# A change to a kernel

A Trainium2 kernel in raw Bass. Each change is traced through the code before it is run; then its result is given, and at the end why.

## The inputs

From the reference program:

~~~python
D_MODEL = 1024
BATCH = 1
SEQ = 128
DEPTH = 2
DEC_BATCH = 1
DEC_SEQ = 512
PAST_LEN = 128
GRID_W = 64
NORM_EPS = 1e-6
M_HEADS = 4
M_DH = 128
M_W = M_HEADS * M_DH
M_CHUNK = 64
G_HEADS = 4
G_DH = 128
G_W = G_HEADS * G_DH
G_CHUNK = 64
CONV_K = 5
A_HEADS = 8
A_KV = 2
A_DH = 64
A_GROUP = A_HEADS // A_KV
A_QW = A_HEADS * A_DH
A_KW = A_KV * A_DH
WINDOW = 128
A_BLOCK = 128
W_LEN = A_BLOCK + 2 * WINDOW
A_SCALE = A_DH ** -0.5
ROPE_BASE = 10000.0
P_HEADS = 8
P_NKEYS = 128
P_EXPERTS = P_NKEYS * P_NKEYS
P_DQ = 256
P_TOPK = 16
P_TOKBLOCK = 128
IN_SPLITS = (M_W, M_W, M_W, 2 * M_HEADS, 2 * M_HEADS, M_W,
             3 * G_W, 2 * G_HEADS, 2 * G_HEADS, G_W,
             A_QW, A_KW, A_KW, 3 * D_MODEL)
N_IN = sum(IN_SPLITS)
kernel_name = "hybrid_mlstm_gdn_swa_peer_diffusion_step"
F32 = jnp.float32
~~~

The reference program's inputs, by name, type and shape:

~~~text
x_prompt: float32 [1, 128, 1024]
x_sample: float32 [1, 512, 1024]
state_mlstm_C: float32 [1, 2, 2, 4, 128, 128]
state_mlstm_n: float32 [1, 2, 2, 4, 128]
state_mlstm_m: float32 [1, 2, 2, 4]
state_gdn_S: float32 [1, 2, 2, 4, 128, 128]
cache_attn_k: float32 [1, 2, 128, 2, 64]
cache_attn_v: float32 [1, 2, 128, 2, 64]
c: float32 [1, 1024]
c_ctx: float32 [1024]
ada_w: float32 [2, 1024, 6144]
ada_b: float32 [2, 6144]
norm1_g: float32 [2, 1024]
norm2_g: float32 [2, 1024]
w_in: float32 [2, 1024, 7968]
m_ig_b: float32 [2, 2, 4]
m_fg_b: float32 [2, 2, 4]
m_norm_g: float32 [2, 512]
g_conv_w: float32 [2, 5, 1536]
g_A_log: float32 [2, 2, 4]
g_dt_bias: float32 [2, 2, 4]
g_norm_g: float32 [2, 128]
a_qnorm_g: float32 [2, 64]
a_knorm_g: float32 [2, 64]
a_sink: float32 [2, 8]
w_br_m: float32 [2, 512, 1024]
w_br_g: float32 [2, 512, 1024]
w_br_a: float32 [2, 512, 1024]
w_out: float32 [2, 1024, 1024]
p_wq: float32 [2, 1024, 2048]
p_keys: float32 [2, 8, 2, 128, 128]
p_u: float32 [2, 16384, 1024]
p_v: float32 [2, 16384, 1024]
~~~

## The kernel

This version passes the check below. Parts that the changes do not touch are left out, as marked.

~~~python
import math
import numpy as np
import concourse.bass as bass
from concourse import mybir
from contextlib import ExitStack, contextmanager
P = 128
DM = 1024
KD = DM // P
DEPTH = 2
NT = 5
TOK = NT * P
NH = 4
# ... lines 13 to 20 left out
PH, PK, PTOP = 8, 128, 16
# ... lines 22 to 71 left out
    before = np.where(col >= row, 0.0, -BIG)
    after = np.where(col <= row, 0.0, -BIG)
# ... lines 74 to 78 left out
def program(nc, A, outs, scratch):
# ... lines 80 to 86 left out
    mm = nc.tensor.matmul
    tr = nc.tensor.transpose
    ds = bass.ds
    V, S, G = nc.vector, nc.scalar, nc.gpsimd
    y_prompt, y_sample, new_C, new_n, new_m, new_S, new_k, new_v = outs
    modd = scratch["mod"]
# ... lines 93 to 95 left out
    with top:
        def sb(scope, name, shape, dt=f32):
            return scope.enter_context(nc.sbuf_tensor(name, shape, dt))
        def sem(name):
            s = stage_scope[-1].enter_context(nc.semaphore(name))
            stage_sems.append(s)
            return s
# ... lines 103 to 111 left out
                    def _(pool):
                        pool.dma_reset()
                        for s in stage_sems:
                            pool.sem_clear(s)
                stage_scope.pop()
        pb = [top.enter_context(nc.psum_tensor(f"pb{i}", [P, 512], f32)) for i in range(8)]
        x = sb(top, "x", [P, NT, DM])
        ident = sb(top, "identity", [P, P])[:, :]
        CON_AT, CON_END = COFF["ones"][0], COFF["resetF"][0]
        condT = sb(top, "condT", [P, KD, 2])
# ... lines 122 to 126 left out
        def dram_cols(w, l, o, n):
            return w[l, :, o:o + n].rearrange("(k p) n -> p k n", p=P)
        chain_sem, chain_at = {}, {}
        def chain(name, eng):
            if name not in chain_sem:
                chain_sem[name], chain_at[name] = sem(f"{name}_chain"), 0
            def link(ins):
                chain_at[name] += 1
                ins.then_inc(chain_sem[name], 1)
                eng.wait_ge(chain_sem[name], chain_at[name])
            return link
        with stage():
            s_con = sem("constants_in")
            s_x = sem("x_in")
            s_cd = sem("cond_in")
            s_sil = sem("cond_done")
            s_lb = sem("base_cleared")
            with nc.Block() as block:
                @block.sync
                def _(sp):
                    sp.dma_start(ident[:, :], A["consts"][:, COFF["ident"][0]:COFF["ident"][0] + P]).then_inc(s_con, 16)
                    sp.dma_start(x[:, 0, :], A["x_prompt"][0, :, :]).then_inc(s_x, 16)
                    sp.dma_start(x[:, 1:NT, :], A["x_sample"][0, :, :].rearrange("(t p) d -> p t d", p=P)).then_inc(s_x, 16)
                    sp.wait_ge(s_con, 16)
                    sp.wait_ge(s_x, 32)
                @block.vector
                def _(dve):
                    V.memset(lbase[:, :], 0.0).then_inc(s_lb, 1)
                    dve.wait_ge(s_lb, 1)
                @block.scalar
                def _(act):
                    act.dma_start(condT[:, :, 0], A["c_ctx"].rearrange("(k p) -> p k", p=P), allow_slow_non_contiguous=True).then_inc(s_cd, 16)
                    act.dma_start(condT[:, :, 1], A["c"][0, :].rearrange("(k p) -> p k", p=P), allow_slow_non_contiguous=True).then_inc(s_cd, 16)
                    act.wait_ge(s_cd, 32)
                    S.activation(condT[:, :, :], condT[:, :, :], ACT.Silu).then_inc(s_sil, 1)
        hT = hS = con = ones = lev = levT = sel = yT = alpha = betar = cols = decbc = None
        def layer(l):
            nonlocal hT, hS, con, ones, lev, levT, sel, yT, alpha, betar, cols, decbc
            with stage():
                stage_modulation(l)
            with ExitStack() as mix:
                con = sb(mix, "con", [P, CON_END - CON_AT])
                ones = K("ones")
                lev, levT = K("lev").rearrange("p (j s) -> p j s", j=7), K("levT").rearrange("p (j s) -> p j s", j=7)
                sel = K("sel").rearrange("p (h s) -> p h s", h=4)
                hS = [sb(mix, f"hS_{n}", [P, KD, TOK], f32r) for n in ("hi", "lo")]
                yT = {}
                alpha = sb(mix, "alpha", [P, TOK])
                betar = sb(mix, "betar", [P, TOK])
                cols = sb(mix, "cols", [P, NT, 4, 16])
                decbc = sb(mix, "decbc", [P, NT, 16])
                with ExitStack() as exact:
                    hT = sb(exact, "hT", [P, KD, TOK])
                    with stage():
                        con_in = sem("con_in")
                        def load_constants(sp):
                            sp.dma_start(con[:, :], A["consts"][:, CON_AT:CON_END]).then_inc(con_in, 16)
                            sp.wait_ge(con_in, 16)
                        stage_norm(0, ahead=load_constants)
                    with stage():
                        stage_rows(l)
                for b, build in enumerate((stage_mlstm, stage_deltanet, stage_attention)):
                    yT[b] = sb(mix, f"yT{b}", [P, 4, TOK])
                    with stage():
                        build(l)
                with stage():
                    stage_merge(l)
            stage_peer(l)
        def product(out, lhs, rhs, n_k):
            for k in range(n_k):
                mm(out, lhs(0, k), rhs(0, k), start=(k == 0), stop=False)
                mm(out, lhs(0, k), rhs(1, k), start=False, stop=False)
# ... lines 199 to 269 stand in the diff
            with ExitStack() as st:
                AB = sb(st, f"modAB{which}", [P, 2, 2, DM])
                junk = sb(st, f"nrm_junk{which}", [P, 2, DM])
                h = h_keep if h_keep is not None else sb(st, "h", [P, NT, DM])
                ss = sb(st, f"nrm_ss{which}", [P, 3, 8])
                with nc.Block() as block:
                    @block.sync
                    def _(sp):
                        for j, part in enumerate((3 * which + 1, 3 * which)):
                            for g in range(2):
                                sp.dma_start(AB[:, j, g, :], modd[g:g + 1, part * DM:(part + 1) * DM].to_broadcast([P, DM])).then_inc(s_in, 16)
                        if ahead:
                            ahead(sp)
                    @block.scalar
                    def _(act):
                        for t in range(NT):
                            if t >= 2:
                                act.wait_ge(s_sq, t - 1)
                            S.activation(junk[:, t % 2, :], x[:, t, :], ACT.Square, accum_out=ss[:, 0, t:t + 1]).then_inc(s_sq, 1)
                        act.wait_ge(s_ms, 1)
                        S.activation(ss[:, 1, 0:NT], ss[:, 2, 0:NT], ACT.Sqrt).then_inc(s_rt, 1)
                        for t in range(NT):
                            act.wait_ge(s_tr, 2 * t + 1)
                            S.activation(hT[:, 0:4, t * P:(t + 1) * P], v4(pb[2 * (t % 2)][:, :]), ACT.Copy).then_inc(s_evA, 1)
                    @block.vector
                    def _(dve):
                        dve.wait_ge(s_sq, NT)
                        V.tensor_scalar(ss[:, 2, 0:NT], ss[:, 0, 0:NT], 1.0 / DM, EPS, ALU.mult, ALU.add).then_inc(s_ms, 1)
                        dve.wait_ge(s_rt, 1)
                        V.reciprocal(ss[:, 0, 0:NT], ss[:, 1, 0:NT]).then_inc(s_rs, 1)
                        dve.wait_ge(s_rs, 1)
                        dve.wait_ge(s_in, 64)
                        for t in range(NT + 1):
                            if t < NT:
                                g = min(t, 1)
                                V.scalar_tensor_tensor(out=h[:, t, :], in0=x[:, t, :], scalar=ss[:, 0, t:t + 1], in1=AB[:, 0, g, :],
                                                       op0=ALU.mult, op1=ALU.mult).then_inc(s_mul, 1)
                                dve.wait_ge(s_mul, t + 1)
                                V.tensor_tensor(h[:, t, :], h[:, t, :], AB[:, 1, g, :], ALU.add).then_inc(s_h, 1)
# ... lines 309 to 312 left out
                    def _(pe):
                        for t in range(NT):
                            pe.wait_ge(s_h, t + 1)
                            if t >= 2:
                                pe.wait_ge(s_evA, t - 1)
                                pe.wait_ge(s_evV, t - 1)
                            for j in range(2):
                                for k in range(4):
                                    last = tr(pb[2 * (t % 2) + j][:, k * P:(k + 1) * P], h[:, t, (4 * j + k) * P:(4 * j + k + 1) * P], ident)
                                last.then_inc(s_tr, 1)
        def stage_rows(l):
            (r_w, r_wz, r_wc, r_clr, r_small, r_p1, r_p2, r_absz, r_exp, r_one, r_ln, r_ea, r_sg, r_mm, r_em, r_ai0, r_ai,
             r_wk0, r_wk, r_dsel, r_dec, r_tr, r_col, r_mout, r_hi, r_lo) = [sem("row_" + n) for n in (
# ... lines 326 to 328 left out
            with ExitStack() as st:
                w16 = sb(st, "w16", [P, 2, KD, 16])
                w1 = sb(st, "w1", [P, KD, P])
                w2 = sb(st, "w2", [P, KD, P])
# ... lines 333 to 340 left out
                with nc.Block() as block:
                    @block.sync
                    def _(sp):
                        for j, o in enumerate((O_MI, O_GA)):
                            sp.dma_start(w16[:, j, :, :], dram_cols(A["w_in"], l, o, 16)).then_inc(r_w, 16)
                        for j, n in enumerate(("resetF", "resetB")):
                            sp.dma_start(rst[:, j, :], A["consts"][:, COFF[n][0]:COFF[n][0] + TOK]).then_inc(r_small, 16)
                        sp.wait_ge(r_clr, 1)
                        for q in range(4):
                            d, isg = q // 2, q % 2
                            column = lambda a: a[l, d, :].rearrange("(h o) -> h o", o=1)
                            r = slice(32 * q, 32 * q + 4)
# ... lines 353 to 360 left out
                        for d, (r, e) in enumerate(((0, P - 1), (64, 0))):
# ... lines 362 to 364 left out
                    def _(pool):
# ... lines 366 to 369 left out
                        for q in range(4):
                            d, isg = q // 2, q % 2
                            lo = w16[:, isg, :, 4 * d:4 * d + 4]
                            hi = w16[:, isg, :, 8 + 4 * d:12 + 4 * d]
                            soft, other = (lo, hi) if isg else (hi, lo)
                            G.tensor_copy(w1[:, :, 32 * q:32 * q + 4], soft).then_inc(r_wc, 1)
                            G.tensor_copy(w2[:, :, 32 * q:32 * q + 4], other).then_inc(r_wc, 1)
                        for k in range(KD):
                            pool.wait_ge(r_hi, k + 1)
                            G.tensor_tensor(hS[1][:, k, :], hT[:, k, :], hS[0][:, k, :], ALU.subtract).then_inc(r_lo, 1)
                    @block.tensor
                    def _(pe):
                        pe.wait_ge(r_wc, 8)
                        for j, (w, done) in enumerate(((w1, r_p1), (w2, r_p2))):
                            for i, (o, n) in enumerate(((0, P), (P, TOK - P))):
                                for k in range(KD):
                                    last = mm(pb[2 * j + i][:, 0:n], w[:, k, :], hT[:, k, o:o + n], start=(k == 0), stop=(k == KD - 1))
                                last.then_inc(done, 1)
                        pe.wait_ge(r_dsel, 1)
                        mm(pb[4][:, 0:80], ones, dsel[:, :, :].rearrange("p c r -> p (c r)"), start=True, stop=True).then_inc(r_dec, 1)
# ... lines 390 to 392 left out
                        for t in range(NT):
                            if t >= 2:
                                pe.wait_ge(r_col, t - 1)
                            for j, a in enumerate((AI, WK, EM, SG)):
# ... lines 397 to 399 left out
                    def _(act):
                        for k in range(KD):
                            S.activation(hS[0][:, k, :], hT[:, k, :], ACT.Copy).then_inc(r_hi, 1)
# ... lines 403 to 418 left out
                    def _(dve):
                        link = chain("dve", dve)
# ... lines 421 to 426 left out
                        V.tensor_scalar(Z[:, 0:P], pb[0][:, 0:P], K("sgn"), sc2[:, 0:1], ALU.mult, ALU.add)
                        link(V.tensor_scalar(Z[:, P:TOK], pb[1][:, :], K("sgn"), sc2[:, 0:1], ALU.mult, ALU.add))
                        V.scalar_tensor_tensor(out=e_[:, :], in0=Z[:, :], scalar=-1.0, in1=Z[:, :], op0=ALU.mult, op1=ALU.max).then_inc(r_absz, 1)
                        dve.wait_ge(r_exp, 1)
                        V.tensor_scalar(e_[:, :], e_[:, :], 1.0, None, ALU.add).then_inc(r_one, 1)
                        dve.wait_ge(r_ln, 1)
                        link(V.scalar_tensor_tensor(out=LF[:, :], in0=Z[:, :], scalar=0.0, in1=e_[:, :], op0=ALU.max, op1=ALU.add))
# ... lines 434 to 436 left out
                        for o, n, bank in ((0, P, 2), (P, TOK - P, 3)):
                            link(V.tensor_scalar(LI[:, o:o + n], pb[bank][:, 0:n], small[:, 1:2], K("isM"), ALU.add, ALU.mult))
                        scan = V.tensor_tensor_scan
                        for r, step in ((slice(0, 32), 1), (slice(64, 96), -1)):
                            for o, n, init in ((0, P, 0.0), (P, TOK - P, small[r, 3:4])):
                                a = slice(o, o + n) if step == 1 else slice(o + n - 1, o - 1 if o else None, -1)
                                scan(out=m_[r, a], data0=LF[r, a], data1=LI[r, a], initial=init, op0=ALU.add, op1=ALU.max).then_inc(r_mm, 1)
                        dve.wait_ge(r_mm, 4)
                        link(scan(out=b[0:64, :], data0=rst[0:64, 0, :], data1=LF[0:64, :], initial=0.0, op0=ALU.mult, op1=ALU.add))
                        link(scan(out=b[64:P, ::-1], data0=rst[64:P, 1, ::-1], data1=LF[64:P, ::-1], initial=0.0, op0=ALU.mult, op1=ALU.add))
                        V.tensor_tensor(alpha[:, :], b[:, :], m_[:, :], ALU.subtract)
                        link(V.tensor_tensor(betar[:, :], LI[:, :], b[:, :], ALU.subtract))
# ... lines 449 to 454 left out
                        V.tensor_tensor(seg(AI), seg(alpha), mp[:, 0, :, None].to_broadcast([P, NT, P]), ALU.add).then_inc(r_ai0, 1)
                        V.tensor_tensor(seg(WK), seg(betar), mp[:, 1, :, None].to_broadcast([P, NT, P]), ALU.add).then_inc(r_wk0, 1)
# ... lines 457 to 459 left out
                        V.tensor_tensor(dsel[:, :, :], K("sel16")[:, None, :].to_broadcast([P, NT, 16]),
                                        mp[:, 2, :, None].to_broadcast([P, NT, 16]), ALU.mult).then_inc(r_dsel, 1)
# ... lines 462 to 467 left out
        CW = 256
        def weight_buffers(scope, name, n_raw=3):
            return ([sb(scope, f"{name}_W{i}", [P, KD, CW]) for i in range(n_raw)],
                    [[sb(scope, f"{name}_W{part}{i}", [P, KD, CW], f32r) for part in ("hi", "lo")] for i in range(2)])
        HALVES = ((0, 320), (320, 320))
        def project(name, chunks, jobs, beside=None):
            beside = beside or {}
            in_ = [sem(f"{name}_w_in{i}") for i in range(3)]
            hi, lo, done, evA, evV = [sem(f"{name}_{n}") for n in ("w_hi", "w_lo", "product", "evac_act", "evac_dve")]
            on_act = ["vector" in beside or j[5] in (ACT.Sigmoid, ACT.Silu) or i % 2 == 0 for i, j in enumerate(jobs)]
            act_before = [sum(on_act[:i]) for i in range(len(jobs) + 1)]
            last_job = {j[0]: i for i, j in enumerate(jobs)}
            def run(l, Wb, Ws):
                n_raw = len(Wb)
                with nc.Block() as block:
                    @block.sync
                    def _(sp):
                        if "sync" in beside:
                            beside["sync"](sp)
                        for n, (w, o) in enumerate(chunks):
                            if n >= n_raw:
                                sp.wait_ge(lo, n - n_raw + 1)
                            sp.dma_start(Wb[n % n_raw][:, :, :], dram_cols(w, l, o, CW)).then_inc(in_[n % n_raw], 16)
                    @block.gpsimd
                    def _(pool):
                        if "gpsimd" in beside:
                            beside["gpsimd"](pool)
                        for n in range(len(chunks)):
                            W, (Wh, Wl) = Wb[n % n_raw], Ws[n % 2]
                            pool.wait_ge(hi, n + 1)
                            G.tensor_tensor(Wl[:, :, :], W[:, :, :], Wh[:, :, :], ALU.subtract).then_inc(lo, 1)
                    @block.tensor
                    def _(pe):
                        if "tensor" in beside:
                            beside["tensor"](pe)
                        for i, (n, kind, c, tokens, pieces, func) in enumerate(jobs):
                            pe.wait_ge(lo, n + 1)
# ... lines 505 to 507 left out
                            if kind == "rows":
                                last = product(pb[i % 8][:, 0:CW], lambda a, k: hS[a][:, k, c * P:(c + 1) * P], lambda a, k: Ws[n % 2][a][:, k, :], KD)
                            else:
                                o, w = tokens
                                last = product(pb[i % 8][:, 0:w], lambda a, k: Ws[n % 2][a][:, k, c * P:(c + 1) * P], lambda a, k: hS[a][:, k, o:o + w], KD)
                            last.then_inc(done, 1)
                    @block.scalar
                    def _(act):
                        def weights_hi(n):
# ... lines 517 to 519 left out
                            S.activation(Ws[n % 2][0][:, :, :], Wb[n % n_raw][:, :, :], ACT.Copy).then_inc(hi, 1)
                        weights_hi(0)
                        for i, (n, kind, c, tokens, pieces, func) in enumerate(jobs):
                            if n + 1 < len(chunks) and (i == 0 or jobs[i - 1][0] != n):
                                weights_hi(n + 1)
                            if on_act[i]:
                                act.wait_ge(done, i + 1)
                                for out, a, b in pieces:
                                    src = pb[i % 8][:, a:b] if len(out.shape) == 2 else pb[i % 8][:, a:b].rearrange("p (h s) -> p h s", s=P)
                                    last = S.activation(out, src, ACT.Copy, scale=func) if isinstance(func, float) else S.activation(out, src, func)
# ... lines 530 to 533 left out
                    def _(dve):
                        if "vector" in beside:
                            beside["vector"](dve, evA)
                        for i, (n, kind, c, tokens, pieces, func) in enumerate(jobs):
                            if not on_act[i]:
                                dve.wait_ge(done, i + 1)
                                for out, a, b in pieces:
                                    src = pb[i % 8][:, a:b] if len(out.shape) == 2 else pb[i % 8][:, a:b].rearrange("p (h s) -> p h s", s=P)
                                    last = V.tensor_scalar(out, src, func, None, ALU.mult)
                                last.then_inc(evV, 1)
            return run
        FT, BT = (0, 1, 2, 3, 4), (0, 4, 3, 2, 1)
        def stage_mlstm(l):
            (m_st_in, m_zero, m_kt, m_ktev, m_D, m_KQ, m_dm, m_E, m_S, m_inter, m_is, m_intra, m_num, m_kw, m_upd, m_C, m_out, m_O) = [
                sem("m_" + n) for n in ("state_in", "zeroed", "k_transposed", "k_tokens", "D", "KQ", "masked", "E", "S", "inter",
                                        "inter_scaled", "intra", "num", "k_weighted", "update", "C", "state_out", "O")]
            with ExitStack() as st:
# ... lines 551 to 566 left out
                with ExitStack() as sc:
# ... lines 568 to 578 left out
                    with nc.Block() as block:
                        @block.sync
                        def _(sp):
                            for d in range(2):
                                sp.dma_start(C[1][d][:, :, 0:DH], A["state_mlstm_C"][0, l, d, :, :, :].rearrange("h d e -> d h e")).then_inc(m_st_in, 16)
                                sp.dma_start(C[1][d][:, :, DH], A["state_mlstm_n"][0, l, d, :, :].rearrange("h d -> d h"),
                                             allow_slow_non_contiguous=True).then_inc(m_st_in, 16)
                            sp.wait_ge(m_C, 2)
                            for d in range(2):
                                sp.dma_start(new_C[0, l, d, :, :, :].rearrange("h d e -> d h e"), C[0][d][:, :, 0:DH]).then_inc(m_out, 16)
                                sp.dma_start(new_n[0, l, d, :, :].rearrange("h d -> d h"), C[0][d][:, :, DH],
                                             allow_slow_non_contiguous=True).then_inc(m_out, 16)
                            sp.wait_ge(m_out, 64)
                        @block.gpsimd
                        def _(pool):
                            for d in range(2):
                                G.memset(C[0][d][:, :, :], 0.0)
                            G.memset(v1[:, :, :, DH:DH + 1], 1.0)
                            G.memset(O[:, :, :], 0.0).then_inc(m_zero, 1)
                            for u, (p, d) in enumerate(units):
                                c = tile(d, p)
                                pool.wait_ge(m_ktev, NT)
                                if u >= 2:
                                    pool.wait_ge(m_upd, u - 1)
                                G.tensor_tensor(kw[d][:, :, :], kt[:, c, :, :],
                                                cols[:, c, 1, 8 * d:8 * d + 4, None].to_broadcast([P, 4, DH]), ALU.mult).then_inc(m_kw, 1)
# ... lines 605 to 654 left out
                        def _(act):
                            for t in range(NT):
                                act.wait_ge(m_kt, t + 1)
                                S.activation(kt[:, t, :, :], v4(pb[6 + t % 2][:, :]), ACT.Copy).then_inc(m_ktev, 1)
# ... lines 659 to 672 left out
                        def _(dve):
                            link = chain("dve", dve)
                            for p in range(NT):
                                for d in range(2):
# ... lines 677 to 679 left out
                                    V.tensor_tensor(v4(E[d][:, :]), v4(bD[d][:, :]), mask[:, None, :].to_broadcast([P, 4, P]), ALU.min).then_inc(m_dm, 1)
# ... lines 681 to 710 left out
        def finish_mixer(which, l, O, gate, gain, width):
            s_in, s_gg, s_sq, s_ms, s_rt, s_y, s_tr, s_ev = [sem(f"fin_{n}") for n in (
                "gain_in", "gate_gained", "squared", "mean_square", "root", "gated", "transposed", "evac")]
            with ExitStack() as st:
# ... lines 715 to 718 left out
                with nc.Block() as block:
                    @block.sync
                    def _(sp):
                        sp.dma_start(g[:, :], gain[l, None, :].to_broadcast([P, width])).then_inc(s_in, 16)
                    @block.scalar
                    def _(act):
                        for t in range(NT):
                            S.activation(sq[:, 4 * t:4 * t + 4, :], Oh[:, 4 * t:4 * t + 4, :], ACT.Square).then_inc(s_sq, 1)
                        act.wait_ge(s_ms, 1)
                        S.activation(ms[:, :], ms[:, :], ACT.Sqrt).then_inc(s_rt, 1)
                        for t in range(NT):
                            act.wait_ge(s_tr, t + 1)
                            S.activation(yT[which][:, :, t * P:(t + 1) * P], v4(pb[t % 2][:, :]), ACT.Copy).then_inc(s_ev, 1)
                    @block.vector
                    def _(dve):
# ... lines 734 to 738 left out
                        V.tensor_scalar(ms[:, :], ms[:, :], 1.0 / DH, EPS, ALU.mult, ALU.add).then_inc(s_ms, 1)
# ... lines 740 to 749 left out
                    def _(pool):
                        pool.wait_ge(s_in, 16)
                        for t in range(NT):
                            gt_ = gate[:, t, :]
                            if width == DH:
                                G.tensor_tensor(v4(gt_), v4(gt_), g[:, None, :].to_broadcast([P, 4, DH]), ALU.mult).then_inc(s_gg, 1)
                            else:
                                G.tensor_tensor(gt_, gt_, g[:, :], ALU.mult).then_inc(s_gg, 1)
                    @block.tensor
                    def _(pe):
                        for t in range(NT):
                            pe.wait_ge(s_y, t + 1)
                            if t >= 2:
                                pe.wait_ge(s_ev, t - 1)
                            for h in range(4):
                                last = tr(pb[t % 2][:, h * P:(h + 1) * P], O[:, t, h * P:(h + 1) * P], ident)
                            last.then_inc(s_tr, 1)
        QW, KVW = AH * ADH, AKV * ADH
        NQK = AH + AKV
        def stage_attention(l):
            (a_small, a_ctx, a_sq, a_ms, a_rt, a_nrm, a_rp, a_kv, a_dup, a_trq, a_evq, a_trk, a_evk, a_sc, a_msk, a_nm, a_df, a_ex, a_es, a_pt,
             a_pe, a_pv, a_o, a_ot, a_oe) = [sem("a_" + n) for n in (
# ... lines 772 to 774 left out
            with ExitStack() as st:
# ... lines 776 to 791 left out
                with nc.Block() as block:
                    @block.sync
                    def _(sp):
                        sp.dma_start(gq[:, :], A["a_qnorm_g"][l, None, :].to_broadcast([P, ADH])).then_inc(a_small, 16)
                        sp.dma_start(gk[:, :], A["a_knorm_g"][l, None, :].to_broadcast([P, ADH])).then_inc(a_small, 16)
                        sp.dma_start(sink[:, :], A["a_sink"][l, None, :].to_broadcast([P, AH])).then_inc(a_small, 16)
# ... lines 798 to 807 left out
                    def _(act):
                        for t in range(NT):
                            if t >= 2:
                                act.wait_ge(a_ms, t - 1)
                            S.activation(sq[:, t % 2, :], a[:, t, 0:NQK * ADH], ACT.Square).then_inc(a_sq, 1)
                        act.wait_ge(a_ms, NT + 1)
                        S.activation(ms[:, :, :], ms[:, :, :], ACT.Sqrt).then_inc(a_rt, 1)
                        for t in range(NT):
                            act.wait_ge(a_trq, t + 1)
                            S.activation(qT[:, :, t * P:(t + 1) * P], v4(pb[t % 2][:, :]), ACT.Copy).then_inc(a_evq, 1)
                    @block.vector
                    def _(dve):
                        link = chain("dve", dve)
                        for t in range(NT):
                            dve.wait_ge(a_sq, t + 1)
                            V.tensor_reduce(ms[:, t, :], sq[:, t % 2, :].rearrange("p (h e) -> p h e", h=NQK), AX.X, ALU.add).then_inc(a_ms, 1)
                        dve.wait_ge(a_ms, NT)
                        V.tensor_scalar(ms[:, :, :], ms[:, :, :], 1.0 / ADH, EPS, ALU.mult, ALU.add).then_inc(a_ms, 1)
# ... lines 826 to 828 left out
                        for t in range(NT):
# ... lines 830 to 832 left out
                            V.tensor_tensor(X[:, AH:, :], X[:, AH:, :], gk[:, None, :].to_broadcast([P, AKV, ADH]), ALU.mult).then_inc(a_nrm, 1)
                            dve.wait_ge(a_nrm, t + 1)
                            if t > 0:
# ... lines 836 to 842 left out
                                V.tensor_tensor(a[:, t, 0:NQK * ADH], a[:, t, 0:NQK * ADH], sq[:, t % 2, :], ALU.add).then_inc(a_rp, 1)
# ... lines 844 to 847 left out
                    def _(pool):
                        pool.wait_ge(a_ctx, 32)
                        for t in [NT] + list(range(NT)):
                            if t == 0:
                                pool.wait_ge(a_nrm, 1)
                            elif t < NT:
                                pool.wait_ge(a_rp, t)
                            src = (kc[:, 0, :] if t == NT else a[:, t, QW:QW + KVW]).rearrange("p (g e) -> p g e", g=AKV)
                            for j in range(2):
                                last = G.tensor_copy(kd[:, t, :, j, :], src)
                            last.then_inc(a_dup, 1)
# ... lines 859 to 873 left out
                with ExitStack() as sc_:
# ... lines 875 to 878 left out
                    lo = (0, 1, 1, 2, 3)
                    hi = (0, 2, 3, 4, 4)
# ... lines 881 to 883 left out
                    with nc.Block() as block:
# ... lines 885 to 936 left out
                        def _(dve):
                            link = chain("dve", dve)
                            def mask(t):
# ... lines 940 to 942 left out
                                for h in range(AH):
                                    i = 8 * t + h
                                    dve.wait_ge(a_sc, i + 1)
                                    if t:
                                        V.scalar_tensor_tensor(out=sc[:, b, h, 0:nk[t]], in0=pb[i % 4][:, 0:nk[t]], scalar=A_SCALE,
                                                               in1=amask[:, mask_at[t]:mask_at[t] + nk[t]], op0=ALU.mult, op1=ALU.add).then_inc(a_msk, 1)
# ... lines 949 to 953 left out
                                V.tensor_tensor(mx[:, b, 1, :], sink[:, :], mx[:, b, 0, :], ALU.subtract).then_inc(a_df, 1)
# ... lines 955 to 960 left out
                            for t in range(NT):
# ... lines 962 to 970 left out
                                V.tensor_tensor(Oa[:, b, :].rearrange("p (h e) -> p h e", h=AH), pb[6][:, :].rearrange("p (h e) -> p h e", h=AH),
                                                mx[:, b, 3, :, None].to_broadcast([P, AH, ADH]), ALU.mult).then_inc(a_o, 1)
                            o_evac(NT - 1)
                        @block.scalar
                        def _(act):
                            for t in range(NT):
# ... lines 977 to 983 left out
                                for h in range(AH):
# ... lines 985 to 988 left out
                                    S.activation(pT[:, h % 2, 0:nk[t]], pb[4 + h % 2][:, 0:nk[t]], ACT.Copy).then_inc(a_pe, 1)
# ... lines 990 to 993 left out
        def stage_deltanet(l):
            (g_cw, g_cwt, g_cwe, g_pad, g_eps, g_cv, g_si, g_sq, g_ss, g_sr, g_ri, g_rb, g_nr, g_ktr, g_kte, g_vte,
             g_bai, g_sp) = [sem("g_" + n) for n in (
                "conv_w_in", "conv_w_transposed", "conv_w_evac", "pads_zeroed", "eps_set", "conv", "silu", "squared", "square_sum", "root",
                "inverse_norm", "inverse_norm_spread", "normed", "kv_transposed", "k_evac", "v_evac", "beta_decay", "spread_set")]
            (g_st_in, g_zero, g_D, g_KK, g_dm, g_E, g_QE, g_ket, g_A, g_at, g_atc, g_T, g_atm, g_X, g_Xc, g_Y, g_kb, g_W, g_Wc, g_vn, g_vnc,
             g_in, g_inc, g_it, g_O, g_up, g_S, g_out) = [sem("g_" + n) for n in (
# ... lines 1001 to 1003 left out
            with ExitStack() as st:
# ... lines 1005 to 1013 left out
                with ExitStack() as cst:
# ... lines 1015 to 1029 left out
                    def conv(dve, evac):
# ... lines 1031 to 1035 left out
                        for c in range(CH):
# ... lines 1037 to 1044 left out
                            V.scalar_tensor_tensor(out=y, in0=qkv[:, c, 4:4 + TCONV], scalar=cw[:, c, 4:5], in1=y,
                                                   op0=ALU.mult, op1=ALU.add).then_inc(g_cv, 1)
# ... lines 1047 to 1059 left out
                with ExitStack() as cst:
# ... lines 1061 to 1065 left out
                    with nc.Block() as block:
                        @block.gpsimd
                        def _(pool):
                            link = chain("pool", pool)
                            link(G.memset(coef[:, 0:1], 1.0))
                            link(G.memset(coef[:, 1:2], EPS))
                            link(G.memset(pick[:, :], 0.0))
                            G.memset(coef[0:4, 0:1], float(DH)).then_inc(g_eps, 1)
                            G.memset(coef[0:4, 1:2], DH * EPS).then_inc(g_eps, 1)
                            G.memset(pick[:, 7:8], 1.0).then_inc(g_eps, 1)
                        @block.scalar
                        def _(act):
# ... lines 1078 to 1084 left out
                            S.activation(root[:, P:TOK], pb[1][0:8, :], ACT.Sqrt, scale=coef[:, 0:1], bias=coef[:, 1:2]).then_inc(g_sr, 1)
                            for i in range(NT):
                                act.wait_ge(g_ktr, i + 1)
                                S.activation(vt[:, i, :], pb[6 + i % 2][:, :], ACT.Copy).then_inc(g_vte, 1)
                        @block.vector
                        def _(dve):
                            V.tensor_copy(spread[:, :, :], ident[0:8, 0:8, None].to_broadcast([8, 8, P])).then_inc(g_sp, 1)
                            dve.wait_ge(g_sr, 1)
                            V.reciprocal(root[:, :], root[:, :]).then_inc(g_ri, 1)
                            for c in range(8):
                                dve.wait_ge(g_rb, c + 1)
                                V.tensor_tensor(qkv[:, c, 0:P], qkv[:, c, 0:P], pb[2 + 2 * (c % 2)][:, 0:P], ALU.mult)
                                V.tensor_tensor(qkv[:, c, P:TOK], qkv[:, c, P:TOK], pb[3 + 2 * (c % 2)][:, :], ALU.mult).then_inc(g_nr, 1)
                            for i in range(NT):
                                dve.wait_ge(g_ktr, NT + i + 1)
                                V.tensor_copy(kt[:, i, :], pb[6 + (NT + i) % 2][:, :]).then_inc(g_kte, 1)
                        @block.tensor
                        def _(pe):
                            pe.wait_ge(g_eps, 3)
                            for c in range(8):
                                pe.wait_ge(g_sq, c + 1)
                                mm(pb[0][0:8, 0:P], pick[:, 7 - c:15 - c], sq[:, c % 2, 0:P], start=(c == 0), stop=(c == 7))
                                mm(pb[1][0:8, :], pick[:, 7 - c:15 - c], sq[:, c % 2, P:TOK], start=(c == 0), stop=(c == 7)).then_inc(g_ss, 1)
# ... lines 1108 to 1131 left out
                with ExitStack() as sc:
# ... lines 1133 to 1140 left out
                    with nc.Block() as block:
                        @block.sync
                        def _(sp):
                            for d in both:
                                sp.dma_start(v4(St[1][d][:, :]), A["state_gdn_S"][0, l, d, :, :, :].rearrange("h d e -> d h e")).then_inc(g_st_in, 16)
                            sp.wait_ge(g_S, 2)
                            for d in both:
                                sp.dma_start(new_S[0, l, d, :, :, :].rearrange("h d e -> d h e"), v4(St[0][d][:, :])).then_inc(g_out, 16)
                            sp.wait_ge(g_out, 32)
                        @block.gpsimd
                        def _(pool):
# ... lines 1152 to 1156 left out
                            for p in range(NT):
                                for d in both:
# ... lines 1159 to 1165 left out
                                    G.tensor_tensor(v4(kd[d][:, :]), k3, cols[:, c, 1, r:r + 4, None].to_broadcast([P, 4, DH]), ALU.mult).then_inc(g_kb, 1)
# ... lines 1167 to 1258 left out
                        def _(act):
                            for p in range(NT):
# ... lines 1261 to 1263 left out
                                for d in both:
                                    act.wait_ge(g_at, 2 * p + d + 1)
                                    S.activation(AtW[d][:, :], bk[d][0][:, :], ACT.Copy).then_inc(g_atc, 1)
                                for j in range(1, NLEV):
                                    for d in both:
                                        act.wait_ge(g_X, 12 * p + 2 * (j - 1) + d + 1)
                                        S.activation(EX[d][:, :], bk[d][1][:, :], ACT.Copy).then_inc(g_Xc, 1)
                                for d in both:
                                    u, c, B = 2 * p + d, tile(d, p), bk[d]
                                    act.wait_ge(g_W, u + 1)
                                    S.activation(AtW[d][:, :], B[1][:, :], ACT.Copy, scale=-1.0).then_inc(g_Wc, 1)
# ... lines 1275 to 1283 left out
                        def _(dve):
                            link = chain("dve", dve)
                            for p in range(NT):
# ... lines 1287 to 1302 left out
                                for d in both:
# ... lines 1304 to 1309 left out
                                    V.tensor_tensor(v4(Tt[d][:, :]), bc(ident), v4(Tt[d][:, :]), ALU.subtract).then_inc(g_T, 1)
                                for j in range(1, NLEV):
                                    for d in both:
# ... lines 1313 to 1316 left out
                                        V.tensor_tensor(Tt[d][:, :], Tt[d][:, :], B[3][:, :], ALU.subtract).then_inc(g_T, 1)
# ... lines 1318 to 1321 left out
                                for d in both:
# ... lines 1323 to 1328 left out
                                    V.tensor_tensor(O[:, c, :], O[:, c, :], it[d][:, :], ALU.add).then_inc(g_O, 1)
# ... lines 1330 to 1343 left out
        def stage_merge(l):
            e_w, e_wb = [[sem(f"e_{n}{i}") for i in range(2)] for n in ("gate_w_in", "branch_w_in")]
            (e_hi, e_lo, e_gt, e_g, e_b, e_sg, e_pr, e_ad, e_tr, e_mhi, e_mlo, e_o, e_om, e_x) = [sem("e_" + n) for n in (
# ... lines 1347 to 1349 left out
            with ExitStack() as st:
                mg = sb(st, "mg", [P, NT, DM])
                Wg = [sb(st, f"e_Wg{i}", [P, KD, CW]) for i in range(2)]
                Ws = [[sb(st, f"e_W{part}{i}", [P, KD, CW], f32r) for part in ("hi", "lo")] for i in range(2)]
# ... lines 1354 to 1359 left out
                with nc.Block() as block:
                    @block.sync
                    def _(sp):
                        for n in range(NG3 + QB):
                            if n >= 2:
                                sp.wait_ge(e_lo, n - 1)
                            if n < NG3:
                                sp.dma_start(Wg[n % 2][:, :, :], dram_cols(A["w_in"], l, O_GATE + CW * n, CW)).then_inc(e_w[n % 2], 16)
# ... lines 1368 to 1370 left out
                            else:
                                sp.dma_start(Wg[n % 2][:, :, :], dram_cols(A["w_out"], l, CW * (n - NG3), CW)).then_inc(e_w[n % 2], 16)
                            if n == 1:
                                for g in range(2):
                                    sp.dma_start(gt[:, g, :], modd[g:g + 1, 2 * DM:3 * DM].to_broadcast([P, DM])).then_inc(e_gt, 16)
# ... lines 1376 to 1378 left out
                    def _(pe):
                        for n in range(NG3):
                            pe.wait_ge(e_lo, n + 1)
                            pe.wait_ge(e_wb[n % 2], 16 * (n // 2 + 1))
                            for t in range(NT):
# ... lines 1384 to 1387 left out
                                product(pb[2 * (i % 2)][:, 0:CW], lambda a, k: hS[a][:, k, ts], lambda a, k: Ws[n % 2][a][:, k, :], KD).then_inc(e_g, 1)
# ... lines 1389 to 1484 left out
        NG = NT * PH
        def stage_experts(l, h2, Wq, kT, vb, wq_in, keys_in):
# ... lines 1487 to 1492 left out
            with ExitStack() as st:
# ... lines 1494 to 1515 left out
                with nc.Block() as block:
                    @block.sync
                    def _(sp):
                        sp.dma_start(gt[:, :], modd[0:1, 5 * DM:6 * DM].to_broadcast([P, DM])).then_inc(x_gt, 16)
                        sp.dma_start(iota[:, :], A["consts"][:, COFF["iota16"][0]:COFF["iota16"][0] + 16]).then_inc(x_iota, 16)
                        sp.wait_ge(x_add, 2)
                        sp.dma_start(gt[:, :], modd[1:2, 5 * DM:6 * DM].to_broadcast([P, DM])).then_inc(x_gt, 16)
# ... lines 1523 to 1540 left out
                    def _(dve):
                        link = chain("dve", dve)
                        def route(i):
# ... lines 1544 to 1546 left out
                            rows = [sc[:, i % 3, c, :] for c in range(2)]
# ... lines 1548 to 1739 left out
                    def _(dve):
                        V.tensor_scalar(lbase[:, :], lbase[:, :], float(NEXP), None, ALU.add).then_inc(nb, 1)
                        dve.wait_ge(nb, 1)
# ... lines 1743 to 1746 left out
                def _(sp):
                    sp.dma_start(y_prompt[0, :, :], x[:, 0, :]).then_inc(y_out, 16)
                    sp.dma_start(y_sample[0, :, :].rearrange("(t p) d -> p t d", p=P), x[:, 1:NT, :]).then_inc(y_out, 16)
                    sp.wait_ge(y_out, 32)
# ... lines 1751 to 1760 left out
def kernel(**inputs):
# ... lines 1762 to 1773 left out
    scratch = {"mod": nc.dram_tensor("mod_rows", (2, 6 * DM), mybir.dt.float32, kind="Internal").ap()}
# ... lines 1775 to 1777 left out
~~~

## The check

Each version is built for the chip and then run in the instruction-level simulator with its race detector on. The run must end, and the outputs must be finite and agree with the reference within bounds. A version can fail by a data race, a semaphore race, a deadlock, NaN or inf, wrong values, a read of memory that it has not written, or a refusal by the build. The simulator fills memory that was never written with NaN and refuses most reads of bytes that still belong to an earlier tile.

## Change 1, to the kernel above

~~~diff
--- before.py
+++ after.py
@@ -199,71 +199,65 @@
                 last = mm(out, lhs(1, k), rhs(0, k), start=False, stop=(k == n_k - 1))
             return last
         def stage_modulation(l):
-            ada_in = [sem(f"ada_in{i}") for i in range(3)]
-            ada_b_in, ada_chi, ada_clo, ada_hi, ada_lo, ada_done, mod_done, mod_out = [sem("ada_" + n) for n in (
-                "bias_in", "cond_hi", "cond_lo", "w_hi", "w_lo", "product", "mod_done", "mod_out")]
-            NLOAD, NCH = 6 * DM // 512, 6 * DM // 256
-            NS = 4
+            NCH, NB = 6 * DM // 512, 8
+            ada_in = [sem(f"ada_in{i}") for i in range(NB)]
+            ada_b_in, ada_done, mod_done, mod_out = [sem("ada_" + n) for n in ("bias_in", "product", "mod_done", "mod_out")]
+            NG = NCH // 4
             with ExitStack() as st:
-                W = [sb(st, f"adaW{i}", [P, KD, 512]) for i in range(3)]
-                Ws = [[sb(st, f"adaW{part}{i}", [P, KD, 256], f32r) for part in ("hi", "lo")] for i in range(NS)]
-                cS = [sb(st, f"cond_{part}", [P, KD, 2], f32r) for part in ("hi", "lo")]
-                bias = sb(st, "adaB", [2, 6 * DM])
-                gains = sb(st, "adaG", [2, 2, DM])
-                mod = sb(st, "mod", [2, 6 * DM])
-                raw = lambda n: W[n // 2 % 3][:, :, 256 * (n % 2):256 * (n % 2) + 256]
+                W = [sb(st, f"adaW{i}", [P, KD, 512]) for i in range(NB)]
+                bias = sb(st, "adaB", [P, NG, 512])
+                gains = sb(st, "adaG", [P, NG, 512])
+                mod = sb(st, "mod", [P, NG, 512])
+                at = lambda n: (slice(32 * (n % 4), 32 * (n % 4) + 2), n // 4)
+                gained = {n: (part, n % 2) for part, first in ((0, 2), (1, 8)) for n in (first, first + 1)}
                 with nc.Block() as block:
                     @block.sync
                     def _(sp):
-                        for n in range(NLOAD):
-                            if n >= 3:
-                                sp.wait_ge(ada_lo, 2 * (n - 2))
-                            sp.dma_start(W[n % 3][:, :, :], dram_cols(A["ada_w"], l, n * 512, 512)).then_inc(ada_in[n % 3], 16)
-                        sp.wait_ge(mod_done, NCH + 2)
-                        sp.dma_start(modd, mod[:, :]).then_inc(mod_out, 16)
-                        sp.wait_ge(mod_out, 16)
+                        for n in range(NCH):
+                            if n >= NB:
+                                sp.wait_ge(ada_done, n - NB + 1)
+                            sp.dma_start(W[n % NB][:, :, :], dram_cols(A["ada_w"], l, n * 512, 512)).then_inc(ada_in[n % NB], 16)
+                        for n in range(NCH):
+                            rows, g = at(n)
+                            sp.wait_ge(mod_done, n + 1)
+                            sp.dma_start(modd[:, n * 512:(n + 1) * 512], mod[rows, g, :]).then_inc(mod_out, 16)
+                        sp.wait_ge(mod_out, 16 * NCH)
                     @block.gpsimd
                     def _(pool):
-                        for j in range(2):
-                            pool.dma_start(bias[j:j + 1, :], A["ada_b"][l, None, :]).then_inc(ada_b_in, 16)
-                            pool.dma_start(gains[j:j + 1, 0, :], A["norm1_g"][l, None, :]).then_inc(ada_b_in, 16)
-                            pool.dma_start(gains[j:j + 1, 1, :], A["norm2_g"][l, None, :]).then_inc(ada_b_in, 16)
-                        pool.wait_ge(ada_b_in, 96)
-                    @block.scalar
-                    def _(act):
-                        S.activation(cS[0][:, :, :], condT[:, :, :], ACT.Copy).then_inc(ada_chi, 1)
                         for n in range(NCH):
-                            act.wait_ge(ada_in[n // 2 % 3], 16 * (n // 6 + 1))
-                            if n >= NS:
-                                act.wait_ge(ada_done, n - NS + 1)
-                            S.activation(Ws[n % NS][0][:, :, :], raw(n), ACT.Copy).then_inc(ada_hi, 1)
+                            rows, g = at(n)
+                            pool.dma_start(bias[rows, g, :], A["ada_b"][l, None, n * 512:(n + 1) * 512].to_broadcast([2, 512])).then_inc(ada_b_in, 16)
+                            if n in gained:
+                                part, half = gained[n]
+                                norm = A["norm2_g" if part else "norm1_g"]
+                                pool.dma_start(gains[rows, g, :], norm[l, None, half * 512:half * 512 + 512].to_broadcast([2, 512])).then_inc(ada_b_in, 16)
+                        pool.wait_ge(ada_b_in, 16 * (NCH + 4))
                     @block.tensor
                     def _(pe):
-                        pe.wait_ge(ada_clo, 1)
-                        for n in range(NCH):
-                            pe.wait_ge(ada_lo, n + 1)
-                            if n >= NS:
-                                pe.wait_ge(mod_done, n - NS + 1)
-                            product(pb[n % NS][0:2, 0:256], lambda a, k: cS[a][:, k, :], lambda a, k: Ws[n % NS][a][:, k, :], KD).then_inc(ada_done, 1)
+                        for g in range(NG):
+                            for k in range(KD):
+                                for j in range(4):
+                                    n = 4 * g + j
+                                    if k == 0:
+                                        pe.wait_ge(ada_in[n % NB], 16 * (n // NB + 1))
+                                        if n >= 8:
+                                            pe.wait_ge(mod_done, n - 7)
+                                    last = mm(pb[n % 8][32 * j:32 * j + 2, :], condT[:, k, :], W[n % NB][:, k, :], start=(k == 0), stop=(k == KD - 1))
+                                    if k == KD - 1:
+                                        last.then_inc(ada_done, 1)
                     @block.vector
                     def _(dve):
-                        dve.wait_ge(ada_chi, 1)
-                        V.tensor_tensor(cS[1][:, :, :], condT[:, :, :], cS[0][:, :, :], ALU.subtract).then_inc(ada_clo, 1)
-                        for n in range(NCH + 2):
-                            if n < NCH:
-                                dve.wait_ge(ada_hi, n + 1)
-                                V.tensor_tensor(Ws[n % NS][1][:, :, :], raw(n), Ws[n % NS][0][:, :, :], ALU.subtract).then_inc(ada_lo, 1)
-                            if n == 2:
-                                dve.wait_ge(ada_b_in, 96)
-                            if n >= 2:
-                                e = n - 2
-                                dve.wait_ge(ada_done, e + 1)
-                                c = slice(e * 256, (e + 1) * 256)
-                                V.tensor_tensor(mod[:, c], pb[e % NS][0:2, 0:256], bias[:, c], ALU.add).then_inc(mod_done, 1)
-                        dve.wait_ge(mod_done, NCH)
-                        for j, o in enumerate((1, 4)):
-                            V.scalar_tensor_tensor(out=mod[:, o * DM:(o + 1) * DM], in0=mod[:, o * DM:(o + 1) * DM], scalar=1.0,
-                                                   in1=gains[:, j, :], op0=ALU.add, op1=ALU.mult).then_inc(mod_done, 1)
+                        dve.wait_ge(ada_b_in, 16 * (NCH + 4))
+                        link = chain("dve", dve)
+                        for n in range(NCH):
+                            rows, g = at(n)
+                            dve.wait_ge(ada_done, n + 1)
+                            if n in gained:
+                                link(V.tensor_tensor(mod[rows, g, :], pb[n % 8][rows, :], bias[rows, g, :], ALU.add))
+                                V.scalar_tensor_tensor(out=mod[rows, g, :], in0=mod[rows, g, :], scalar=1.0, in1=gains[rows, g, :],
+                                                       op0=ALU.add, op1=ALU.mult).then_inc(mod_done, 1)
+                            else:
+                                V.tensor_tensor(mod[rows, g, :], pb[n % 8][rows, :], bias[rows, g, :], ALU.add).then_inc(mod_done, 1)
         def stage_norm(which, h_keep=None, ahead=None):
             s_in, s_sq, s_ms, s_rt, s_rs, s_mul, s_h, s_tr, s_evA, s_evV = [
                 sem(n) for n in ("nrm_in", "nrm_sq", "nrm_ms", "nrm_root", "nrm_rstd", "nrm_mul", "nrm_h", "nrm_tr", "nrm_evA", "nrm_evV")]
~~~

### Trace

1. The hunks, in order.
   - Setup: `NCH` becomes 6*1024//512 = 12, `NB` = 8, `NG` = 3. There are eight `ada_in` semaphores plus four others. The hi/lo semaphores, `Ws` and `cS` go.
   - Buffers: `W` is eight [P,8,512] tiles. `bias`, `gains` and `mod` are [P,3,512]. `at(n)` gives rows 32*(n%4)..+2 and slot n//4; `gained` maps n = 2, 3, 8, 9.
   - sync: 12 weight loads, then 12 stores to `modd`, counted in `mod_out`.
   - gpsimd: 12 bias and 4 gain DMAs on `ada_b_in`.
   - scalar: block removed.
   - tensor: fp32 matmuls into `pb[n % 8]`, rows 32j..32j+1.
   - vector: evacuation per chunk, with a `dve` chain for gained chunks.

2. Space. The old stage held 3*16 + 8*8 + 24 + 8 + 24 = 168 KiB per partition. The new one holds 8*16 + 3*6 = 146 KiB. The surrounding tensors are unchanged, so space shrinks by 22 KiB. Semaphores go from 11 to 12, plus the chain one, 13; small against 256.

3. Weight slots. Loads n = 0..7 go out at once, each on its own semaphore. Load 8 waits `ada_done` >= 1, load 11 waits `ada_done` >= 4. Does `ada_done` count chunks in order? In group 0 the increments occur at k = 7 for j = 0, 1, 2, 3, so value 1 means the last reader of `W[0]`, value 4 the last reader of `W[3]`. MATMULs complete in program order, by the Trainium skill's TensorE page, so all eight k reads of a chunk are over. The overwrite is ordered.

4. Weight waits. PE waits only at k == 0: n = 0..7 wait 16, n = 8..11 wait 32 on `ada_in[0..3]`. The wait stands earlier on the same queue than k = 1..7, which read the same slot. Can two loads mix in one semaphore? The second load on `ada_in[0]` is issued after `ada_done` 1, hence after the wait for 16 was passed. Each wait has a single full count behind it.

5. PSUM banks. Group 0 uses banks 0..3, group 1 banks 4..7, group 2 banks 0..3 again. Four accumulation groups are open together, interleaved over j. Could one `start=True` clear another's written bits? The cleared zone is one bank and the quadrants written; chunks 0..3 sit in four different banks, so none touches another. Reuse: n = 8 waits `mod_done` >= 1, n = 11 waits >= 4, and DVE increments once per chunk in order. The evacuation of the old content is therefore complete.

6. Bank collision. After `ada_done` 1, DVE reads bank 0 rows 0..1 while PE finishes banks 1..3 and goes on to 4..7. The middle chunk n = 5 (bank 5, rows 32..33) is read only after `ada_done` 6, and no later matmul writes that bank. For n = 9, bank 1 was read by chunk 1 and PE waits `mod_done` 2. DVE reading n = 8 in bank 0 follows `ada_done` 9. No overlap is found.

7. Is the matmul operand legal? Stationary is `condT[:, k, :]`, [128,2] fp32 at partition 0; moving is [128,512] fp32; the output is 512 fp32, exactly one bank. Output starts are 0, 32, 64, 96, the four column-tile positions allowed, and two columns fit a 32-wide tile. All contract 128 rows, so no two row tiles meet in a bank. Both operands are plain fp32, which `stage_rows` also multiplies (`w1` by `hT`), so no f32r rounding producer is demanded here. How the builder picks the tile position is unseen; the start partition of the output determines it on the chip.

8. The sum. Each chunk accumulates k = 0..7 with start at 0 and stop at 7, over `condT[:, k, :]` and `W[...][:, k, :]` with the same (k p) split on both. Full fp32 replaces the three-term hi/lo product, so precision should not fall.

9. Removed scalar and vector splitting. It produced `cS` and `Ws`, which nobody in the new code reads. Its waits guarded those buffers and the raw `W` slots; the slot guard is now `ada_done`. `condT` was finished in the previous stage. That stage's unchanged exit ordered the former readers, ScalarE and VectorE, as well, though its lines are partly left out, and TensorE becomes the reader now. Does anything there protect only ScalarE? `stage()` encloses each Block for all engines and its pool clears every stage semaphore, which presupposes that all engines have arrived; the printed lines show no fault.

10. Bias and gains. Chunk n gets `ada_b` columns 512n..512n+511 broadcast to rows 32j, 32j+1. The gained map gives n = 2 → norm1 half 0, 3 → norm1 half 1, 8 → norm2 half 0, 9 → norm2 half 1. Columns 1024..2047 and 4096..5119 match the old `o = 1` and `o = 4`. There are 16 DMAs, and DVE waits 16*16 = 256, the complete total, so sharing one semaphore cannot release it early. Sources of shape [1,512] broadcast like the `gain[l, None, :]` ones.

11. DVE arithmetic. For n = 2, rows are 64..65, slot 0: `link(...)` writes mod and waits, then the in-place `scalar_tensor_tensor` computes (mod + 1) * gain. The read-after-write is closed by the chain wait. Its SBUF inputs all start at partition 64, one quadrant; the `tensor_tensor` has one PSUM input. Non-gained chunks write once. Slots of n and n + 4 share rows but not g.

12. Does the chain semaphore survive into the wrong stage? `chain` caches by name in `chain_sem`, while `sem` belongs to the stage. `stage_rows`, `stage_mlstm` and `stage_attention` each call `chain("dve", dve)` in stages of their own. For these calls to have a live semaphore, the cache must be renewed per stage; that line is left out. Either place of renewal, entry or exit, suits a use in this stage as well.

13. Stores. SP waits `mod_done` n + 1, then stores two rows to columns 512n. For n = 2 the increment sits on the second instruction, so the stored value is final. The last wait is 192 = 12*16, the full total, before the stage ends and `stage_norm` reads `modd`. The 12 destinations are disjoint and cover 6144 columns of both rows.

14. Could the queues block each other? SP's final load needs `ada_done` 4, which needs only loads 0..3. PE's n = 8 needs load 8 and `mod_done` 1; DVE needs bias DMAs and `ada_done` 1. SP reaches the stores after all loads. No cycle forms.

15. Weighing: no fault was met. The riskiest new access is the group-2 matmul into banks 0..3 beside DVE evacuation, closed by `pe.wait_ge(mod_done, n - 7)`. What remains is the builder's treatment of fp32 output at partition 96 and the unprinted stage lines. The forecast is that the version should pass.

Verdict before the run: it passes the check (chance of passing: 87 in 100).

### Result

The version passed the check. It also gave the right result on a Trainium2 chip.

## Why change 1 passed

A near version failed with a data race:

~~~text
PsumBankConflict: PSUM bank conflict (core 0): PE WRITE(pb0) and the earlier DVE READ(pb0) both use PSUM bank 0, partitions 0-31, and nothing orders them: the earlier instruction is DVE instruction #2 and engine PE is only synchronized with DVE instructions through #1.
Prior Instruction I-400 : DVE TensorTensor wait:S[ada_product]>=1 out=[dt.float32@mod_set:[[1536, 2], [1, 512]]] in=[dt.float32@pb0_set:[[512, 2], [1, 512]], dt.float32@adaB_set:[[1536, 2], [1, 512]]] op=AluOpType.add  update:S[ada_mod_done]++1
[cut]
~~~

From that version to this one:

~~~diff
--- before.py
+++ after.py
@@ -241,4 +241,6 @@
                                     if k == 0:
                                         pe.wait_ge(ada_in[n % NB], 16 * (n // NB + 1))
+                                        if n >= 8:
+                                            pe.wait_ge(mod_done, n - 7)
                                     last = mm(pb[n % 8][32 * j:32 * j + 2, :], condT[:, k, :], W[n % NB][:, k, :], start=(k == 0), stop=(k == KD - 1))
                                     if k == KD - 1:
~~~

The easiest place to break is the return to a PSUM bank. There are 12 chunks and `pb[n % 8]`, so chunks 8 to 11 write banks 0 to 3, which DVE read for chunks 0 to 3. The output rows are `32 * j`, and n and n - 8 share j, so bank and quadrant are both the same. `pe.wait_ge(mod_done, n - 7)` keeps this right: chunk 8 waits for 1, chunk 11 for 4, and DVE increments `mod_done` once per chunk, in order, on the last instruction of the chunk.

The near version lacks just the two added lines. Its message names I-400, the DVE `TensorTensor` that waits `S[ada_product]>=1` and reads `pb0`. That is the evacuation of chunk 0, and the conflicting PE write to bank 0, partitions 0-31, is the one for chunk 8. The remaining wait, on `ada_in[n % NB]`, follows a load released by `ada_done`, which PE itself increments, so it proves nothing about DVE. The deciding rule is the PSUM page's: two engines may not touch one bank and quadrant at once, and software must order them. The old code held the same guard as `pe.wait_ge(mod_done, n - NS + 1)`.

The passing version also ran correctly on the chip; the near version has no chip run shown.

The trace in hindsight. The forecast was right. Step 5 decided it, with chunk 8 waiting for 1 and chunk 11 for 4, and step 15 named the same wait as the riskiest place. The recount agrees: 146 KiB against 168 KiB plus 128 bytes for `cS`, 13 semaphores with the chain, 256 for `ada_b_in`, 192 for `mod_out`. Steps 9 and 12 rested on left-out lines of `stage()` and on where the chain cache is renewed. The pass settles that doubt for this kernel, and also the doubt in steps 7 and 15 about an fp32 output starting at partition 96.

To carry over. When matmul outputs rotate over PSUM banks, find the first chunk that returns to a bank and check that TensorE waits for the evacuating engine's count for that bank's previous chunk. A wait on the reloaded weights does not order it if that reload was released only by TensorE's own count.
